# A change to a kernel

A Trainium2 kernel in raw Bass. Each change is traced through the code before it is run; then its result is given, and at the end why.

## The inputs

From the reference program:

~~~python
D_MODEL = 1024
BATCH = 1
SEQ = 512
DEPTH = 2
CHUNK = 64
Q_BLOCK = 128
MIX_WIDTH = D_MODEL
FOX_HEADS = 8
FOX_HEAD_DIM = 64
FOX_WIDTH = FOX_HEADS * FOX_HEAD_DIM
RET_HEADS = 4
RET_HEAD_DIM = 128
RET_WIDTH = RET_HEADS * RET_HEAD_DIM
IN_WIDTH = 3 * FOX_WIDTH + FOX_HEADS + 4 * RET_WIDTH
ROPE_BASE = 10000.0
N_GROUPS = 4
EXPERTS_PER_GROUP = 8
N_EXPERTS = N_GROUPS * EXPERTS_PER_GROUP
TOP_K_INNER = 2
D_EXPERT = D_MODEL // 2
DISPATCH_BLOCK = 128
RMS_EPS = 1e-6
kernel_name = 'hybrid_fox_retnet_hmoe_trunk'
_drawn_inputs = setup_inputs
def setup_inputs(seed: int = 0) -> dict:
    key = jax.random.key(seed)
    ks = jax.random.split(key, 14)
    f32 = jnp.float32
    def nrm(k, shape, scale):
        return jax.random.normal(k, shape, f32) * scale
    return {
        'x': nrm(ks[0], (BATCH, SEQ, D_MODEL), 1.0),
        'norm_mix_w': 1.0 + nrm(ks[1], (DEPTH, D_MODEL), 0.1),
        'w_in': nrm(ks[2], (DEPTH, D_MODEL, IN_WIDTH), D_MODEL ** -0.5),
        'fox_forget_b': jax.random.uniform(ks[3], (DEPTH, FOX_HEADS), f32, 1.0, 3.0),
        'w_out': nrm(ks[4], (DEPTH, MIX_WIDTH, D_MODEL), MIX_WIDTH ** -0.5),
        'norm_ffn_w': 1.0 + nrm(ks[5], (DEPTH, D_MODEL), 0.1),
        'w_router_group': nrm(ks[6], (DEPTH, D_MODEL, N_GROUPS), D_MODEL ** -0.5),
        'b_router_group': nrm(ks[7], (DEPTH, N_GROUPS), 0.01),
        'w_router_expert': nrm(ks[8], (DEPTH, D_MODEL, N_EXPERTS), D_MODEL ** -0.5),
        'b_router_expert': nrm(ks[9], (DEPTH, N_EXPERTS), 0.01),
        'w_expert_gate': nrm(ks[10], (DEPTH, N_EXPERTS, D_MODEL, D_EXPERT), D_MODEL ** -0.5),
        'w_expert_up': nrm(ks[11], (DEPTH, N_EXPERTS, D_MODEL, D_EXPERT), D_MODEL ** -0.5),
        'w_expert_down': nrm(ks[12], (DEPTH, N_EXPERTS, D_EXPERT, D_MODEL), D_EXPERT ** -0.5),
        'norm_final_w': 1.0 + nrm(ks[13], (D_MODEL,), 0.1),
    }
def setup_inputs(seed=0):
    import zlib
    import numpy as np
    out = dict(_drawn_inputs(seed))
    spreads = {}
    factors = {'b_router_group': 3.272}
    for name, (base, spread) in spreads.items():
        noise = np.random.default_rng([zlib.crc32(name.encode()), seed]).standard_normal(out[name].shape)
        drawn = base * np.exp(spread * noise) if base else spread * noise
        out[name] = __import__('jax').numpy.asarray(drawn.astype(out[name].dtype))
    for name, factor in factors.items():
        out[name] = (out[name] * factor).astype(out[name].dtype)
    return out
~~~

## The kernel

This version passes the check below. Parts that the changes do not touch are left out, as marked.

~~~python
import numpy as np
import concourse.bass as bass
from concourse import mybir
from contextlib import ExitStack
F32 = mybir.dt.float32
F32R = mybir.dt.float32r
I32 = mybir.dt.int32
ALU = mybir.AluOpType
ACT = mybir.ActivationFunctionType
AX = mybir.AxisListType
P = 128
DEPTH, T, D = 2, 512, 1024
NT = T // P
KC = D // P
FH, FD = 8, 64
RH, RD = 4, 128
CHUNK = 64
NG, EPG, TOPK = 4, 8, 2
NE = NG * EPG
DE = D // 2
EPS = 1e-6
ROPE_BASE = 10000.0
NEG = -3.0e38
SLOTS = 64
MAXBLK = T // SLOTS
NOV = max(k for k in range(NE * MAXBLK)
          if min(k, NE) * (SLOTS + 1) + max(k - NE, 0) * SLOTS <= T * TOPK)
NCOL = NE + NOV + 1
EXPERT = 2 * KC * DE + (DE // P) * D
RING = 3
SLAB = KC * P
HT0 = 0
KT0 = HT0 + 2 * KC * T
FV0 = EXPERT
RQ0 = FV0 + NT * 512
RK0 = RQ0 + RH * T
RV0 = RK0 + RH * T
RG0 = RV0 + NT * 512
DK0 = RG0 + RH * T
WR0 = 2 * EXPERT
WS0 = WR0 + 3 * SLAB
QT0 = 3 * EXPERT - FH * T
WO0 = WR0
WK0 = RING * EXPERT
MX0 = WK0
PB0 = MX0 + KC * T
PLEN = P * NT * (NT + 1) // 2
PT0 = PB0 + 2 * PLEN
TA0 = PT0 + PLEN
CS0 = TA0 + 2 * T
AREA = CS0 + 2 * T
XN0 = PT0
XG0 = PB0
XT0 = XG0 + 3 * 512
SG0 = XT0 + 512
HH0 = SG0 + 256
HX0 = HH0 + 256
YY0 = HX0 + 256
WB0 = YY0 + 3 * 512
assert WB0 + 512 <= CS0 and DK0 + RH * T <= 2 * EXPERT and KT0 + FH * T <= EXPERT
assert WS0 + 4 * SLAB <= QT0 and WO0 + KC * D <= QT0
YC0 = EXPERT - NT * 2 * D
def pblk(qb):
    return P * qb * (qb + 1) // 2
def tblk(j):
    return sum(T - P * i for i in range(j))
def const_layout():
    parts = [("ident", P), ("mask", P), ("ones", P), ("lower", P), ("slot", P), ("col", NCOL), ("exp", NE),
             ("g", NG), ("o", EPG), ("over", MAXBLK - 1), ("step", MAXBLK - 1), ("blk", NOV),
             ("val", NT * TOPK), ("tok", NT), ("half", 1), ("eps", 1), ("one", 1)]
    at, out = 0, {}
    for name, n in parts:
        out[name] = (at, at + n)
        at += n
    return out, at
CONST, NCONST = const_layout()
# ... lines 77 to 79 left out
    def put(name, v):
        c[:, CONST[name][0]:CONST[name][1]] = v
# ... lines 82 to 111 left out
KINDS = ("fq", "fk", "fv", "rq", "rk", "rv", "rg")
FF_COL = 3 * FH * FD
UNITS = [("ff",)] + [(kind, i) for kind in KINDS for i in range(4)]
COLUMN = {("ff",): FF_COL}
COLUMN.update({(kind, i): 512 * n + P * i + (FH if n >= 3 else 0) for n, kind in enumerate(KINDS) for i in range(4)})
NU = len(UNITS)
# ... lines 118 to 121 left out
        before = UNITS[n - 1]
# ... lines 123 to 154 left out
STEPS = steps()
def banks():
    acc, uses, where = 0, [0] * 8, {}
    for s in STEPS:
        kind = s[0]
        if kind == "S":
            b = 2 + s[2] % 2
        elif kind == "PT":
            b = 4 + s[2] % 2
        elif kind == "PV":
            s = ("O", s[1] // 2)
            b = 6 + s[1] % 2
        elif kind == "RS":
            b = 2 + s[2]
        elif kind == "RV":
            b = 6 + s[1] % 2
        elif kind == "lg":
            s, b = ("lg",), 2
        elif kind == "rank":
            b = 3
        elif kind == "table":
            b = 4
        else:
            b = acc % 2
            acc += 1
# ... lines 180 to 183 left out
WHERE, USES = banks()
def trunk_kernel(nc, x, norm_mix_w, w_in, fox_forget_b, w_out, norm_ffn_w, w_router_group, b_router_group,
                 w_router_expert, b_router_expert, w_expert_gate, w_expert_up, w_expert_down, norm_final_w,
                 const, rope, decay, out):
    with ExitStack() as ctx:
        def sb(name, shape, dt=F32):
            return ctx.enter_context(nc.sbuf_tensor(name, shape, dt))
        def sem(name):
            return ctx.enter_context(nc.semaphore(name))
        rows_dram = nc.dram_tensor("rows", [2 * T, 512], F32, kind="Internal").ap()
        pair_dram = nc.dram_tensor("pairs", [2 * TOPK * T, 512], F32, kind="Internal").ap()
        area = sb("area", [P, AREA])
        area_base = nc.sbuf_base - 4 * AREA
        xres = sb("xres", [P, NT, D])
        kst = sb("kst", [P, NCONST])
        rtw = sb("rtw", [P, DEPTH, KC, NG + NE])
        rtb = sb("rtb", [P, DEPTH, NG + NE])
        nmw = sb("nmw", [P, DEPTH, KC])
        nfw = sb("nfw", [P, DEPTH, KC])
        fgb = sb("fgb", [FH, DEPTH])
        stat = sb("stat", [P, 32])
        rowsum = sb("rowsum", [P, 16])
# ... lines 206 to 212 left out
        ove = sb("ove", [1, NOV], I32)
        def k(name):
            return kst[:, CONST[name][0]:CONST[name][1]]
        def at(start, n, parts=P):
            return area[0:parts, start:start + n]
        def split(name, start, shape):
            return nc.alloc_sbuf_tensor_at(name, [P, *shape], F32R, offset=area_base + 4 * start)
        h_hi = split("h_hi", HT0, [KC, T])
        h_lo = split("h_lo", HT0 + KC * T, [KC, T])
        w_hi = [split(f"w_hi{i}", WS0 + 2 * i * SLAB, [KC, P]) for i in range(2)]
        w_lo = [split(f"w_lo{i}", WS0 + (2 * i + 1) * SLAB, [KC, P]) for i in range(2)]
        qT = at(QT0, FH * T).rearrange("p (h t) -> p h t", h=FH)
        kT = at(KT0, FH * T).rearrange("p (h t) -> p h t", h=FH)
        fv = at(FV0, NT * 512).rearrange("p (t n) -> p t n", t=NT)
        rq = at(RQ0, RH * T).rearrange("p (h t) -> p h t", h=RH)
        rk = at(RK0, RH * T).rearrange("p (h t) -> p h t", h=RH)
        rv = at(RV0, NT * 512).rearrange("p (t n) -> p t n", t=NT)
        rg = at(RG0, RH * T).rearrange("p (h t) -> p h t", h=RH)
        dk = at(DK0, RH * T).rearrange("p (h t) -> p h t", h=RH)
        slab = [at(WR0 + i * SLAB, SLAB).rearrange("p (c n) -> p c n", c=KC) for i in range(3)]
        wo = [at(WO0 + i * KC * 512, KC * 512).rearrange("p (c n) -> p c n", c=KC) for i in range(2)]
        mixed = at(MX0, KC * T).rearrange("p (c t) -> p c t", c=KC)
        xn_mix = at(MX0, NT * D).rearrange("p (t n) -> p t n", t=NT)
        prob = [at(PB0 + i * PLEN, PLEN) for i in range(2)]
        probT = at(PT0, PLEN)
        tmp = [at(TA0 + i * T, T) for i in range(2)]
        cos, sin = at(CS0, T), at(CS0 + T, T)
        hT2 = [at(PB0 + i * D, D).rearrange("p (c t) -> p c t", c=KC) for i in range(2)]
        xn2 = [at(XN0 + i * D, D) for i in range(2)]
# ... lines 242 to 253 left out
        def rt(*shape):
            n = int(np.prod(shape))
            v = at(free[0], n)
            free[0] += n
            if len(shape) == 1:
                return v
            names = "abcd"[:len(shape)]
            return v.rearrange(f"p ({' '.join(names)}) -> p {' '.join(names)}",
                               **{c: s for c, s in zip(names, shape)})
# ... lines 263 to 282 left out
        tabs = rt(3 * NCOL)
        assert free[0] <= PB0
        routing_end = free[0]
        hotR = at(PB0, NT * TOPK * P).rearrange("p (k t s) -> p k t s", t=NT, k=TOPK)
        hotC = at(PB0 + NT * TOPK * P, 3 * NT * TOPK * NCOL).rearrange(
            "p (k t v c) -> p k t v c", t=NT, k=TOPK, v=3)
        assert PB0 + NT * TOPK * (P + 3 * NCOL) <= WB0
        bank = [ctx.enter_context(nc.psum_tensor(f"bank{i}", [P, 512], F32)) for i in range(8)]
        full = [sem(f"bank{i}_full") for i in range(8)]
        freed = [sem(f"bank{i}_free") for i in range(8)]
        s_const, s_small, s_x = sem("const_loaded"), sem("small_loaded"), sem("x_loaded")
        s_slab = [sem(f"slab{i}_loaded") for i in range(3)]
        s_whi, s_wlo = sem("slab_hi_ready"), sem("slab_lo_ready")
        s_hhi = sem("input_hi_ready")
        s_wo = [sem(f"w_out{i}_loaded") for i in range(2)]
        s_decay = sem("decay_loaded")
        s_fz = sem("forget_gate_abs_ready")
        s_fl = sem("forget_gate_ln_ready")
        s_ffc = sem("forget_sums_ready")
        s_kaug = sem("forget_sums_in_keys")
        s_ones = sem("query_ones_set")
# ... lines 304 to 343 left out
        ov = [{n: sem(f"further{l}_{n}") for n in (
            "idx", "gathered", "weights", "xt_full", "xt", "gate_up", "silu", "hidden", "hx_full", "hx",
            "down", "out", "scattered")} for l in range(DEPTH)]
        def result(name, layer):
            b, n = WHERE[name]
            return b, layer * USES[b] + n + 1
        def is_full(eng, name, layer):
            b, n = result(name, layer)
            eng.wait_ge(full[b], n)
        def is_taken(eng, name, layer):
            b, n = result(name, layer)
            eng.wait_ge(freed[b], 2 * n)
        def may_fill(eng, name, layer):
            b, n = result(name, layer)
            if not isinstance(n, int) or n > 1:
                eng.wait_ge(freed[b], 2 * (n - 1))
        block = ctx.enter_context(nc.Block())
        @block.sync
        def _(sp):
            sp.dma_start(kst[:, :], const).then_inc(s_const, 16)
            for t in range(NT):
                sp.dma_start(xres[:, t, :], x[0, t * P:(t + 1) * P, :]).then_inc(s_x, 16)
            for l in range(DEPTH):
                sp.dma_start(nmw[:, l, :], norm_mix_w[l].rearrange("(c p) -> p c", p=P),
                             allow_slow_non_contiguous=True).then_inc(s_small, 16)
                sp.dma_start(nfw[:, l, :], norm_ffn_w[l].rearrange("(c p) -> p c", p=P),
                             allow_slow_non_contiguous=True).then_inc(s_small, 16)
                sp.dma_start(fgb[:, l:l + 1], fox_forget_b[l].rearrange("(h a) -> h a", a=1)).then_inc(s_small, 16)
            for l in range(DEPTH):
                sp.dma_start(rtw[:, l, :, 0:NG], w_router_group[l].rearrange("(c p) n -> p c n", p=P)
                             ).then_inc(s_small, 16)
                sp.dma_start(rtw[:, l, :, NG:], w_router_expert[l].rearrange("(c p) n -> p c n", p=P)
                             ).then_inc(s_small, 16)
                sp.dma_start(rtb[:, l, 0:NG], b_router_group[l:l + 1, :].broadcast_to([P, NG])
                             ).then_inc(s_small, 16)
                sp.dma_start(rtb[:, l, NG:], b_router_expert[l:l + 1, :].broadcast_to([P, NE])
                             ).then_inc(s_small, 16)
            def load_slab(layer, n):
                g = layer * NU + n
                if g >= 3:
                    sp.wait_ge(s_wlo, g - 2)
                c = COLUMN[UNITS[n]]
                sp.dma_start(slab[g % 3], w_in[layer, :, c:c + P].rearrange("(c p) n -> p c n", p=P)
                             ).then_inc(s_slab[g % 3], 16)
            def load_gate_up(layer, e, slot):
                sp.dma_start(wexp[slot][0][:, 0, :, :], w_expert_gate[layer, bass.ds(e, 1), :, :]
                             .rearrange("a (c p) n -> p (a c) n", p=P)).then_inc(s_w[slot][0], 16)
                sp.dma_start(wexp[slot][0][:, 1, :, :], w_expert_up[layer, bass.ds(e, 1), :, :]
                             .rearrange("a (c p) n -> p (a c) n", p=P)).then_inc(s_w[slot][0], 16)
            def load_down(layer, e, slot):
                sp.dma_start(wexp[slot][1], w_expert_down[layer, bass.ds(e, 1), :, :]
                             .rearrange("a (c p) n -> p (a c) n", p=P)).then_inc(s_w[slot][1], 16)
            for layer in range(DEPTH):
                if layer == 0:
                    for n in range(3):
                        load_slab(layer, n)
                    sp.dma_start(at(CS0, 2 * T), rope).then_inc(s_decay, 16)
                if layer > 0:
                    sp.wait_ge(s_yf, layer * NE)
                sp.dma_start(at(DK0, RH * T), decay).then_inc(s_decay, 16)
                sp.wait_ge(s_ffc, layer + 1)
                sp.dma_start(kT[FD:FD + 1, :, :], negc).then_inc(s_kaug, 16)
                for n in range(3, NU):
                    load_slab(layer, n)
                is_full(sp, UNITS[-1], layer)
                for i in range(2):
                    sp.dma_start(wo[i], w_out[layer, :, 512 * i:512 * (i + 1)].rearrange("(c p) n -> p c n", p=P)
                                 ).then_inc(s_wo[i], 16)
                is_full(sp, ("RS", 0, 0), layer)
                load_gate_up(layer, 0, 0)
                load_down(layer, 0, 0)
                sp.wait_ge(s_ret, RH * (layer + 1))
                load_gate_up(layer, 1, 1)
                load_down(layer, 1, 1)
                is_full(sp, ("wo", 3, 1), layer)
                load_gate_up(layer, 2, 2)
                load_down(layer, 2, 2)
                def load_expert(e, slot):
                    sp.wait_ge(s_gu, e + (layer * NE - RING + 1))
                    load_gate_up(layer, e, slot)
                    sp.wait_ge(s_yf, e + (layer * NE - RING + 1))
                    load_down(layer, e, slot)
# ... lines 426 to 436 left out
                        ex = sp.value_load(ove[0:1, bass.ds(j, 1)], min_val=0, max_val=NE - 1)
                        sp.wait_ge(o["idx"], j + 1)
                        sp.dma_start(wexp[0][0][:, 0, :, :], w_expert_gate[layer, bass.ds(ex, 1), :, :]
                                     .rearrange("a (c p) n -> p (a c) n", p=P)).then_inc(o["weights"], 16)
                        sp.dma_start(wexp[0][0][:, 1, :, :], w_expert_up[layer, bass.ds(ex, 1), :, :]
                                     .rearrange("a (c p) n -> p (a c) n", p=P)).then_inc(o["weights"], 16)
                        sp.dma_start(wexp[0][1], w_expert_down[layer, bass.ds(ex, 1), :, :]
                                     .rearrange("a (c p) n -> p (a c) n", p=P)).then_inc(o["weights"], 16)
                if layer + 1 < DEPTH:
                    for n in range(3):
                        load_slab(layer + 1, n)
                sp.wait_ge(s_moe, layer + 1)
                for t in range(NT):
                    src = pair_dram[4 * t * P:4 * (t + 1) * P, :].rearrange("(p a) n -> p (a n)", a=4)
                    sp.dma_start(yc[t], src).then_inc(s_yc[t], 16)
            fw = at(EXPERT, D)
            sp.wait_ge(s_yf, DEPTH * NE)
            sp.dma_start(fw, norm_final_w.rearrange("(a n) -> a n", a=1).broadcast_to([P, D])).then_inc(s_fw, 16)
            for t in range(NT):
                sp.wait_ge(s_fin, t + 1)
                sp.dma_start(out[0, t * P:(t + 1) * P, :], at(MX0 + t * D, D)).then_inc(s_out, 16)
            sp.wait_ge(s_out, 16 * NT)
        @block.gpsimd
        def _(pool):
            for layer in range(DEPTH):
                for n in range(NU):
                    g = layer * NU + n
                    pool.wait_ge(s_whi, g + 1)
                    nc.gpsimd.tensor_tensor(w_lo[g % 2][:, :, :], slab[g % 3], w_hi[g % 2][:, :, :].bitcast(F32),
                                            ALU.subtract).then_inc(s_wlo, 1)
                    if n == 2:
                        pool.wait_ge(s_wlo, g + 1)
                        nc.gpsimd.memset(qT[FD:FD + 1, :, :], 1.0).then_inc(s_ones, 1)
                        pool.wait_ge(s_ones, layer + 1)
                for t in range(NT):
                    pool.wait_ge(s_xn2, layer * NT + t + 1)
                    pool.dma_start(rows_dram[2 * t * P:2 * (t + 1) * P, :].rearrange("(p a) n -> p (a n)", a=2),
                                   xn2[t % 2]).then_inc(s_rows[t % 2], 16)
# ... lines 475 to 477 left out
                def move(e, i):
                    nc.gpsimd.tensor_copy(gcur[:, i:i + 1], gath[:, bass.ds(e, 1)])
                    nc.gpsimd.tensor_copy(scur[:, i:i + 1], scat[:, bass.ds(e, 1)])
                    nc.gpsimd.tensor_copy(wcur[:, i:i + 1], wgt[:, bass.ds(e, 1)]).then_inc(s_idx, 1)
                    pool.wait_ge(s_idx, e + (layer * NE + 1))
                    pool.sem_inc(s_passed, 1)
                    pool.indirect_dma_start(out=xg[i], out_offset=None, in_=rows_dram,
                                            in_offset=bass.IndirectOffsetOnAxis(ap=gcur[:, i:i + 1], axis=0),
                                            bounds_check=2 * T - 1, oob_is_err=False).then_inc(s_gat[i], 16)
                def scatter(e, i):
                    pool.wait_ge(s_y, e + (layer * NE + 1))
                    pool.sem_inc(s_passed, 1)
                    pool.indirect_dma_start(out=pair_dram,
                                            out_offset=bass.IndirectOffsetOnAxis(ap=scur[:, i:i + 1], axis=0),
                                            in_=yy[i], in_offset=None, bounds_check=2 * TOPK * T - 1,
                                            oob_is_err=False).then_inc(s_sc[i], 16)
                for e in range(RING - 1):
                    move(e, e)
                def step(e, i, full_step, turns):
                    if full_step:
                        g = (i + 2) % RING
                        if turns is not None:
                            pool.wait_ge(s_xtf, e + layer * NE)
                            pool.wait_ge(s_sc[g], turns)
                        move(e + 2, g)
                    scatter(e, i)
                def per(i):
                    return len(range(i, NE, RING))
# ... lines 506 to 519 left out
                with pool.Fori(0, NOV) as j:
                    with pool.If(n_more > j):
                        nc.gpsimd.tensor_copy(gcur[:, 3:4], gath[:, bass.ds(j + NE, 1)])
                        nc.gpsimd.tensor_copy(scur[:, 3:4], scat[:, bass.ds(j + NE, 1)])
                        nc.gpsimd.tensor_copy(wcur[:, 3:4], wgt[:, bass.ds(j + NE, 1)]).then_inc(o["idx"], 1)
                        pool.wait_ge(o["idx"], j + 1)
                        pool.sem_inc(s_passed, 1)
# ... lines 527 to 541 left out
        def _(act):
            chain = [0]
            def link(ins):
                chain[0] += 1
                ins.then_inc(s_act, 1)
                act.wait_ge(s_act, chain[0])
            def rstd(src, t, junk, sig):
                link(nc.scalar.activation(junk, src, ACT.Square, accum_out=stat[:, t:t + 1]))
                link(nc.scalar.activation(stat[:, 8 + t:9 + t], stat[:, t:t + 1], ACT.Ln, bias=k("eps"),
                                          scale=1.0 / D))
                nc.scalar.activation(stat[:, 16 + t:17 + t], stat[:, 8 + t:9 + t], ACT.Exp, scale=-0.5
                                     ).then_inc(sig, 1)
            act.wait_ge(s_const, 16)
            for layer in range(DEPTH):
                act.preload_act_table_set("natural_log_exp_and_others")
                def split_slab(n):
                    g = layer * NU + n
                    act.wait_ge(s_slab[g % 3], 16 * (g // 3 + 1))
                    nc.scalar.activation(w_hi[g % 2][:, :, :], slab[g % 3], ACT.Copy).then_inc(s_whi, 1)
                split_slab(0)
                split_slab(1)
                for t in range(NT):
                    if layer == 0:
                        act.wait_ge(s_x, 16 * NT)
                    else:
                        act.wait_ge(s_xready, layer * NT + t + 1)
                    rstd(xres[:, t, :], t, at(PB0, D), s_rstd)
                if layer == 0:
                    act.wait_ge(s_small, 16 * 7 * DEPTH)
                rot = layer * 2 * RH
                gate = layer * RH
                srow = layer * FH * NT
                for s in STEPS:
                    kind = s[0]
                    if s in UNITS and UNITS.index(s) + 2 < NU:
                        is_full(act, s, layer)
                        split_slab(UNITS.index(s) + 2)
                    if kind == "normT":
                        c = s[1]
                        b, n = result(s, layer)
                        is_full(act, s, layer)
                        nc.scalar.activation(h_hi[:, c, :], bank[b][:, :], ACT.Copy,
                                             scale=nmw[:, layer, c:c + 1]).then_inc(s_hhi, 1)
                    elif kind == "ff":
                        act.wait_ge(s_fz, layer + 1)
                        link(nc.scalar.activation(at(TA0 + T, T, FH), at(PB0 + T, T, FH), ACT.Exp, scale=-1.0))
                        nc.scalar.activation(at(PB0 + 2 * T, T, FH), at(TA0 + T, T, FH), ACT.Ln,
                                             bias=k("one")[0:FH, :]).then_inc(s_fl, 1)
                    elif kind == "fq":
                        b, n = result(s, layer)
                        is_full(act, s, layer)
                        for i in range(2):
                            nc.scalar.activation(qT[0:FD, 2 * s[1] + i, :], bank[b][i * FD:(i + 1) * FD, :], ACT.Copy,
                                                 scale=FD ** -0.5).then_inc(freed[b], 1)
                    elif kind in ("fv", "rv"):
                        b, n = result(s, layer)
                        is_full(act, s, layer)
                        if kind == "fv":
                            act.wait_ge(s_kaug, 16 * (layer + 1))
                        else:
                            act.wait_ge(s_rot, rot)
                        nc.scalar.activation(tmp[s[1] % 2], bank[b][:, :], ACT.Copy).then_inc(freed[b], 2)
                    elif kind == "vT":
                        b, n = result(s, layer)
# ... lines 606 to 645 left out
                    elif kind == "PV" and s[1] % 2 and s[2] == NT - 1:
                        m = s[1] // 2
                        b, n = result(("O", m), layer)
                        is_full(act, ("O", m), layer)
                        nc.scalar.activation(mixed[:, m, :], bank[b][:, :], ACT.Copy).then_inc(freed[b], 2)
                    elif kind == "RV":
                        r = s[1]
                        b, n = result(s, layer)
                        is_full(act, s, layer)
                        if r < 2:
                            act.wait_ge(s_gate, gate)
                        else:
                            act.wait_ge(s_ret, layer * RH + r - 1)
                        nc.scalar.activation(tmp[r % 2], bank[b][:, :], ACT.Square).then_inc(s_sq, 1)
                        nc.scalar.activation(probT[:, T * (r % 2):T * (r % 2 + 1)], bank[b][:, :], ACT.Copy
                                             ).then_inc(freed[b], 2)
                    elif kind == "RN":
                        r = s[1]
                        b, n = result(s, layer)
                        is_full(act, s, layer)
                        m = mixed[:, RH + r, :]
                        link(nc.scalar.activation(m, bank[b][:, :], ACT.Ln, bias=k("eps"), scale=1.0 / RD))
                        nc.scalar.activation(m, m, ACT.Exp, scale=-0.5).then_inc(s_rln, 1)
                    elif kind == "wo" and s[2] == 1:
                        t = s[1]
                        act.wait_ge(s_xmid, layer * NT + t + 1)
                        if t >= 2:
                            is_full(act, ("fT", t - 2, 1), layer)
                            act.wait_ge(s_rows[t % 2], 16 * (layer * (NT // 2) + t // 2))
                        rstd(xres[:, t, :], t, xn2[t % 2], s_rstd2)
                act.wait_ge(s_rin, 2 * layer + 1)
                nc.scalar.activation(gs, gs, ACT.Exp).then_inc(s_rexp, 1)
                act.wait_ge(s_rin, 2 * layer + 2)
                nc.scalar.activation(ed, ed, ACT.Exp).then_inc(s_rexp, 1)
                act.preload_act_table_set("silu_and_others")
                act.wait_ge(s_tab, layer + 1)
                def expert(e, i, scattered):
                    act.wait_ge(s_gu, e + (layer * NE + 1))
                    nc.scalar.activation(sg, bank[1][:, 0:256], ACT.Silu).then_inc(s_sg, 1)
                    act.wait_ge(s_yf, e + (layer * NE + 1))
                    act.wait_ge(s_idx, e + (layer * NE + 1))
                    if scattered is not None:
                        act.wait_ge(s_sc[i], scattered)
                    nc.scalar.activation(yy[i], bank[3][:, :], ACT.Copy, scale=wcur[:, i:i + 1]).then_inc(s_y, 1)
                def per(i):
                    return len(range(i, NE, RING))
# ... lines 692 to 701 left out
                with act.Fori(0, NOV) as j:
                    with act.If(n_more > j):
                        act.wait_ge(o["gate_up"], j + 1)
                        nc.scalar.activation(sg, bank[1][:, 0:256], ACT.Silu).then_inc(o["silu"], 1)
                        act.wait_ge(o["down"], j + 1)
                        nc.scalar.activation(yy[0], bank[3][:, :], ACT.Copy, scale=wcur[:, 3:4]).then_inc(o["out"], 1)
            act.preload_act_table_set("natural_log_exp_and_others")
            for t in range(NT):
                act.wait_ge(s_xready, DEPTH * NT + t + 1)
                rstd(xres[:, t, :], t, at(PB0, D), s_rstd)
        @block.vector
        def _(dve):
            chain = [0]
            def link(ins):
                chain[0] += 1
                ins.then_inc(s_dve, 1)
                dve.wait_ge(s_dve, chain[0])
            tt, ts, red = nc.vector.tensor_tensor, nc.vector.tensor_scalar, nc.vector.tensor_reduce
            def ffn_rows(layer, t):
                dve.wait_ge(s_rstd2, layer * NT + t + 1)
                ts(xn2[t % 2], xres[:, t, :], stat[:, 16 + t:17 + t], None, ALU.mult).then_inc(s_xn2, 1)
            def over(v, n):
                return v.unsqueeze(1).broadcast_to([P, n, v.shape[1]])
            def each(v, n):
                return v.unsqueeze(len(v.shape)).broadcast_to([*v.shape, n])
            def first_of(scores, best, index, onehot, scratch, n):
                link(tt(scratch, scores, each(best, n), ALU.is_equal))
                link(tt(scratch, scratch, over(index, NT), ALU.mult))
                link(red(i1, scratch, AX.X, ALU.min))
                link(tt(onehot, over(index, NT), each(i1, n), ALU.is_equal))
            def route(layer):
# ... lines 733 to 739 left out
                link(red(gmax, g_log, AX.X, ALU.max))
                tt(gs, g_log, each(gmax, NG), ALU.subtract).then_inc(s_rin, 1)
                first_of(g_log, gmax, k("g"), og, gf, NG)
                link(tt(em, e_log, each(og, EPG), ALU.mult))
# ... lines 744 to 760 left out
                def picked(i, v):
                    link(tt(rsel, a12.rearrange("p k t g e -> p k t (g e)"), v, ALU.mult))
                    link(red(pick[:, i, :, :], rsel, AX.X, ALU.add))
                    return pick[:, i, :, :].rearrange("p k t -> p (k t)")
# ... lines 765 to 801 left out
                b, n = result(("table",), layer)
                is_full(dve, ("table",), layer)
                val, tok, w_ = (bank[b][:, NCOL * i:NCOL * (i + 1)] for i in range(3))
                link(ts(tabs[:, 0:NCOL], val, 0.0, 1.0e6, ALU.is_equal, ALU.mult))
                link(ts(tabs[:, NCOL:2 * NCOL], val, 2.0, k("half"), ALU.mult, ALU.add))
                link(ts(tabs[:, 2 * NCOL:], tok, 2.0, k("half"), ALU.mult, ALU.add))
                link(tt(gath[:, :], tabs[:, 2 * NCOL:], tabs[:, 0:NCOL], ALU.add))
                link(nc.vector.scalar_tensor_tensor(out=scat[:, :], in0=tabs[:, 0:NCOL], scalar=-2.0,
                                                    in1=tabs[:, NCOL:2 * NCOL], op0=ALU.add, op1=ALU.add))
                nc.vector.tensor_copy(wgt[:, :], w_).then_inc(freed[b], 2)
                is_taken(dve, ("table",), layer)
                dve.sem_inc(s_tab, 1)
            dve.wait_ge(s_const, 16)
            dve.wait_ge(s_x, 16 * NT)
            dve.wait_ge(s_small, 16 * 7 * DEPTH)
            for layer in range(DEPTH):
                for t in range(NT):
                    dve.wait_ge(s_rstd, layer * NT + t + 1)
                    ts(xn_mix[:, t, :], xres[:, t, :], stat[:, 16 + t:17 + t], None, ALU.mult).then_inc(s_xn, 1)
                rot = layer * 2 * RH
                gate = layer * RH
                srow = layer * FH * NT
                for s in STEPS:
                    kind = s[0]
                    if kind == "normT":
                        c = s[1]
                        b, n = result(s, layer)
                        dve.wait_ge(s_hhi, layer * KC + c + 1)
                        nc.vector.scalar_tensor_tensor(out=h_lo[:, c, :], in0=bank[b][:, :],
                                                       scalar=nmw[:, layer, c:c + 1], in1=h_hi[:, c, :].bitcast(F32),
                                                       op0=ALU.mult, op1=ALU.subtract).then_inc(freed[b], 2)
                    elif kind == "ff":
                        b, n = result(s, layer)
                        is_full(dve, s, layer)
                        z, az, ln = at(PB0, T, FH), at(PB0 + T, T, FH), at(PB0 + 2 * T, T, FH)
                        ts(z, bank[b][0:FH, :], fgb[:, layer:layer + 1], None, ALU.add).then_inc(freed[b], 2)
                        is_taken(dve, s, layer)
                        link(ts(at(PB0 + 3 * T, T, FH), z, -1.0, None, ALU.mult))
# ... lines 840 to 925 left out
                def expert(e, last):
                    dve.wait_ge(s_sg, e + (layer * NE + 1))
                    tt(hh, sg, bank[1][:, 256:512], ALU.mult).then_inc(s_h, 1)
                    if not last:
                        take_input(e + 1)
                    dve.wait_ge(s_hxf, e + (layer * NE + 1))
                    nc.vector.tensor_copy(at(HX0, 256), bank[2][:, 0:256]).then_inc(s_hx, 1)
                def take_input(e):
                    dve.wait_ge(s_xtf, e + (layer * NE + 1))
                    tt(at(XT0, 512), bank[0][:, :], at(WB0, 512), ALU.mult).then_inc(s_xt, 1)
# ... lines 936 to 951 left out
                for t in range(NT):
                    dve.wait_ge(s_yc[t], 16 * (layer + 1))
                    link(tt(xres[:, t, :], xres[:, t, :], yc[t][:, 0:D], ALU.add))
                    tt(xres[:, t, :], xres[:, t, :], yc[t][:, D:2 * D], ALU.add).then_inc(s_xready, 1)
                    dve.wait_ge(s_xready, (layer + 1) * NT + t + 1)
            dve.wait_ge(s_fw, 16)
            for t in range(NT):
                dve.wait_ge(s_rstd, DEPTH * NT + t + 1)
                link(ts(at(MX0 + t * D, D), xres[:, t, :], stat[:, 16 + t:17 + t], None, ALU.mult))
                tt(at(MX0 + t * D, D), at(MX0 + t * D, D), at(EXPERT, D), ALU.mult).then_inc(s_fin, 1)
        @block.tensor
        def _(pe):
            mm, tr = nc.tensor.matmul, nc.tensor.transpose
            ident = k("ident")
            pe.wait_ge(s_const, 16)
            for layer in range(DEPTH):
                srow = layer * FH * NT
                for s in STEPS:
                    kind = s[0]
                    if kind in ("PV", "lg"):
                        name = ("O", s[1] // 2) if kind == "PV" else ("lg",)
                        first = s[1] % 2 == 0 and s[2] == 0 if kind == "PV" else s[1] == 0
                    else:
                        name, first = s, True
                    b, n = result(name, layer)
                    o = bank[b]
                    if first:
                        may_fill(pe, name, layer)
                    if kind == "normT":
                        if s[1] == 0:
                            pe.wait_ge(s_xn, NT * (layer + 1))
                        for t in range(NT):
                            last = tr(o[:, P * t:P * (t + 1)], xn_mix[:, t, P * s[1]:P * (s[1] + 1)], ident)
                    elif s in UNITS:
                        g = layer * NU + UNITS.index(s)
                        if kind == "ff":
                            is_taken(pe, ("normT", KC - 2), layer)
                            is_taken(pe, ("normT", KC - 1), layer)
                        pe.wait_ge(s_wlo, g + 1)
                        hi, lo = w_hi[g % 2], w_lo[g % 2]
                        for c in range(KC):
                            mm(o[:, :], hi[:, c, :], h_hi[:, c, :], start=(c == 0), stop=False)
                            mm(o[:, :], hi[:, c, :], h_lo[:, c, :], start=False, stop=False)
                            last = mm(o[:, :], lo[:, c, :], h_hi[:, c, :], start=False, stop=(c == KC - 1))
                    elif kind == "vT":
                        is_taken(pe, s[1:], layer)
                        for t in range(NT):
                            last = tr(o[:, P * t:P * (t + 1)], tmp[s[2] % 2][:, P * t:P * (t + 1)], ident)
                    elif kind == "S":
                        h, qb = s[1], s[2]
                        if h == 0 and qb == 0:
                            pe.wait_ge(s_kaug, 16 * (layer + 1))
                            pe.wait_ge(s_ones, layer + 1)
                            for i in range(4):
                                is_taken(pe, ("fq", i), layer)
                                is_taken(pe, ("fk", i), layer)
                        last = mm(o[:, 0:P * (qb + 1)], qT[0:FD + 1, h, P * qb:P * (qb + 1)],
                                  kT[0:FD + 1, h, 0:P * (qb + 1)], start=True, stop=True)
                    elif kind == "PT":
                        h, j = s[1], s[2]
# ... lines 1012 to 1089 left out
                def input_transpose(e, i, gathered):
                    pe.wait_ge(s_gat[i], gathered)
                    for j in range(4):
                        last = tr(bank[0][:, P * j:P * (j + 1)], xg[i][:, P * j:P * (j + 1)], ident)
                    last.then_inc(s_xtf, 1)
                def gate_up(slot):
                    w = wexp[slot][0]
                    for c in range(KC):
                        for half in range(2):
                            last = mm(bank[1][SLOTS * half:SLOTS * (half + 1), :], xT[:, c % 4, c // 4, :],
                                      w[:, :, c, 256 * half:256 * (half + 1)], start=(c == 0), stop=(c == KC - 1))
                    return last
                def hidden_transpose():
                    for j in range(2):
                        last = tr(bank[2][:, P * j:P * (j + 1)], hh[:, P * j:P * (j + 1)], ident)
                    return last
                def down(slot):
                    w = wexp[slot][1]
                    for c in range(4):
                        for half in range(2):
                            last = mm(bank[3][SLOTS * half:SLOTS * (half + 1), :], hx[:, c % 2, c // 2, :],
                                      w[:, c, 512 * half:512 * (half + 1)], start=(c == 0), stop=(c == 3))
                    return last
                def expert(e, i, loads, next_gathered):
                    g = e + (layer * NE + 1)
                    pe.wait_ge(s_xt, g)
                    pe.wait_ge(s_w[i][0], loads * 2)
                    gate_up(i).then_inc(s_gu, 1)
                    if next_gathered is not None:
                        input_transpose(e + 1, (i + 1) % RING, next_gathered)
                    pe.wait_ge(s_h, g)
                    hidden_transpose().then_inc(s_hxf, 1)
                    pe.wait_ge(s_hx, g)
                    pe.wait_ge(s_w[i][1], loads)
                    down(i).then_inc(s_yf, 1)
                def per(i):
                    return len(range(i, NE, RING))
# ... lines 1127 to 1151 left out
_INS = ["x", "norm_mix_w", "w_in", "fox_forget_b", "w_out", "norm_ffn_w", "w_router_group", "b_router_group",
        "w_router_expert", "b_router_expert", "w_expert_gate", "w_expert_up", "w_expert_down", "norm_final_w"]
def kernel(**inputs):
# ... lines 1155 to 1160 left out
    for name, a in [(n, _np.ascontiguousarray(inputs[n])) for n in _INS] + list(constants().items()):
        arrays[f"in_{name}_dram"] = a
        args[name] = nc.dram_tensor(f"in_{name}_dram", a.shape, _mybir.dt.from_np(a.dtype), kind="ExternalInput").ap()
    args["out"] = nc.dram_tensor("out_dram", (1, T, D), F32, kind="ExternalOutput").ap()
# ... lines 1165 to 1168 left out
~~~

## The check

Each version is built for the chip and then run in the instruction-level simulator with its race detector on. The run must end, and the outputs must be finite and agree with the reference within bounds. A version can fail by a data race, a semaphore race, a deadlock, NaN or inf, wrong values, a read of memory that it has not written, or a refusal by the build. The simulator fills memory that was never written with NaN and refuses most reads of bytes that still belong to an earlier tile.

## Change 1, to the kernel above

~~~diff
--- before.py
+++ after.py
@@ -37,8 +37,9 @@
 RV0 = RK0 + RH * T
 RG0 = RV0 + NT * 512
 DK0 = RG0 + RH * T
+RAW, CUT = 2, 3
 WR0 = 2 * EXPERT
-WS0 = WR0 + 3 * SLAB
+WS0 = WR0 + RAW * SLAB
 QT0 = 3 * EXPERT - FH * T
 WO0 = WR0
 WK0 = RING * EXPERT
@@ -58,7 +59,7 @@
 YY0 = HX0 + 256
 WB0 = YY0 + 3 * 512
 assert WB0 + 512 <= CS0 and DK0 + RH * T <= 2 * EXPERT and KT0 + FH * T <= EXPERT
-assert WS0 + 4 * SLAB <= QT0 and WO0 + KC * D <= QT0
+assert WS0 + 2 * CUT * SLAB <= QT0 and WO0 + KC * D <= QT0
 YC0 = EXPERT - NT * 2 * D
 def pblk(qb):
     return P * qb * (qb + 1) // 2
@@ -163,7 +164,11 @@
             b = 4 + s[2] % 2
         elif kind == "PV":
             s = ("O", s[1] // 2)
-            b = 6 + s[1] % 2
+            b = 6
+        elif kind == "vT":
+            b = 7
+        elif kind == "normT":
+            b = s[1]
         elif kind == "RS":
             b = 2 + s[2]
         elif kind == "RV":
@@ -219,8 +224,8 @@
             return nc.alloc_sbuf_tensor_at(name, [P, *shape], F32R, offset=area_base + 4 * start)
         h_hi = split("h_hi", HT0, [KC, T])
         h_lo = split("h_lo", HT0 + KC * T, [KC, T])
-        w_hi = [split(f"w_hi{i}", WS0 + 2 * i * SLAB, [KC, P]) for i in range(2)]
-        w_lo = [split(f"w_lo{i}", WS0 + (2 * i + 1) * SLAB, [KC, P]) for i in range(2)]
+        w_hi = [split(f"w_hi{i}", WS0 + 2 * i * SLAB, [KC, P]) for i in range(CUT)]
+        w_lo = [split(f"w_lo{i}", WS0 + (2 * i + 1) * SLAB, [KC, P]) for i in range(CUT)]
         qT = at(QT0, FH * T).rearrange("p (h t) -> p h t", h=FH)
         kT = at(KT0, FH * T).rearrange("p (h t) -> p h t", h=FH)
         fv = at(FV0, NT * 512).rearrange("p (t n) -> p t n", t=NT)
@@ -229,7 +234,7 @@
         rv = at(RV0, NT * 512).rearrange("p (t n) -> p t n", t=NT)
         rg = at(RG0, RH * T).rearrange("p (h t) -> p h t", h=RH)
         dk = at(DK0, RH * T).rearrange("p (h t) -> p h t", h=RH)
-        slab = [at(WR0 + i * SLAB, SLAB).rearrange("p (c n) -> p c n", c=KC) for i in range(3)]
+        slab = [at(WR0 + i * SLAB, SLAB).rearrange("p (c n) -> p c n", c=KC) for i in range(RAW)]
         wo = [at(WO0 + i * KC * 512, KC * 512).rearrange("p (c n) -> p c n", c=KC) for i in range(2)]
         mixed = at(MX0, KC * T).rearrange("p (c t) -> p c t", c=KC)
         xn_mix = at(MX0, NT * D).rearrange("p (t n) -> p t n", t=NT)
@@ -290,8 +295,9 @@
         bank = [ctx.enter_context(nc.psum_tensor(f"bank{i}", [P, 512], F32)) for i in range(8)]
         full = [sem(f"bank{i}_full") for i in range(8)]
         freed = [sem(f"bank{i}_free") for i in range(8)]
-        s_const, s_small, s_x = sem("const_loaded"), sem("small_loaded"), sem("x_loaded")
-        s_slab = [sem(f"slab{i}_loaded") for i in range(3)]
+        s_const, s_small = sem("const_loaded"), sem("small_loaded")
+        s_x = [sem(f"x{t}_loaded") for t in range(NT)]
+        s_slab = [sem(f"slab{i}_loaded") for i in range(RAW)]
         s_whi, s_wlo = sem("slab_hi_ready"), sem("slab_lo_ready")
         s_hhi = sem("input_hi_ready")
         s_wo = [sem(f"w_out{i}_loaded") for i in range(2)]
@@ -362,29 +368,14 @@
         def _(sp):
             sp.dma_start(kst[:, :], const).then_inc(s_const, 16)
             for t in range(NT):
-                sp.dma_start(xres[:, t, :], x[0, t * P:(t + 1) * P, :]).then_inc(s_x, 16)
-            for l in range(DEPTH):
-                sp.dma_start(nmw[:, l, :], norm_mix_w[l].rearrange("(c p) -> p c", p=P),
-                             allow_slow_non_contiguous=True).then_inc(s_small, 16)
-                sp.dma_start(nfw[:, l, :], norm_ffn_w[l].rearrange("(c p) -> p c", p=P),
-                             allow_slow_non_contiguous=True).then_inc(s_small, 16)
-                sp.dma_start(fgb[:, l:l + 1], fox_forget_b[l].rearrange("(h a) -> h a", a=1)).then_inc(s_small, 16)
-            for l in range(DEPTH):
-                sp.dma_start(rtw[:, l, :, 0:NG], w_router_group[l].rearrange("(c p) n -> p c n", p=P)
-                             ).then_inc(s_small, 16)
-                sp.dma_start(rtw[:, l, :, NG:], w_router_expert[l].rearrange("(c p) n -> p c n", p=P)
-                             ).then_inc(s_small, 16)
-                sp.dma_start(rtb[:, l, 0:NG], b_router_group[l:l + 1, :].broadcast_to([P, NG])
-                             ).then_inc(s_small, 16)
-                sp.dma_start(rtb[:, l, NG:], b_router_expert[l:l + 1, :].broadcast_to([P, NE])
-                             ).then_inc(s_small, 16)
+                sp.dma_start(xres[:, t, :], x[0, t * P:(t + 1) * P, :]).then_inc(s_x[t], 16)
             def load_slab(layer, n):
                 g = layer * NU + n
-                if g >= 3:
-                    sp.wait_ge(s_wlo, g - 2)
+                if g >= RAW:
+                    sp.wait_ge(s_wlo, g - RAW + 1)
                 c = COLUMN[UNITS[n]]
-                sp.dma_start(slab[g % 3], w_in[layer, :, c:c + P].rearrange("(c p) n -> p c n", p=P)
-                             ).then_inc(s_slab[g % 3], 16)
+                sp.dma_start(slab[g % RAW], w_in[layer, :, c:c + P].rearrange("(c p) n -> p c n", p=P)
+                             ).then_inc(s_slab[g % RAW], 16)
             def load_gate_up(layer, e, slot):
                 sp.dma_start(wexp[slot][0][:, 0, :, :], w_expert_gate[layer, bass.ds(e, 1), :, :]
                              .rearrange("a (c p) n -> p (a c) n", p=P)).then_inc(s_w[slot][0], 16)
@@ -395,15 +386,30 @@
                              .rearrange("a (c p) n -> p (a c) n", p=P)).then_inc(s_w[slot][1], 16)
             for layer in range(DEPTH):
                 if layer == 0:
-                    for n in range(3):
+                    for n in range(RAW):
                         load_slab(layer, n)
+                    for l in range(DEPTH):
+                        sp.dma_start(nmw[:, l, :], norm_mix_w[l].rearrange("(c p) -> p c", p=P),
+                                     allow_slow_non_contiguous=True).then_inc(s_small, 16)
+                        sp.dma_start(nfw[:, l, :], norm_ffn_w[l].rearrange("(c p) -> p c", p=P),
+                                     allow_slow_non_contiguous=True).then_inc(s_small, 16)
+                        sp.dma_start(fgb[:, l:l + 1], fox_forget_b[l].rearrange("(h a) -> h a", a=1)).then_inc(s_small, 16)
+                    for l in range(DEPTH):
+                        sp.dma_start(rtw[:, l, :, 0:NG], w_router_group[l].rearrange("(c p) n -> p c n", p=P)
+                                     ).then_inc(s_small, 16)
+                        sp.dma_start(rtw[:, l, :, NG:], w_router_expert[l].rearrange("(c p) n -> p c n", p=P)
+                                     ).then_inc(s_small, 16)
+                        sp.dma_start(rtb[:, l, 0:NG], b_router_group[l:l + 1, :].broadcast_to([P, NG])
+                                     ).then_inc(s_small, 16)
+                        sp.dma_start(rtb[:, l, NG:], b_router_expert[l:l + 1, :].broadcast_to([P, NE])
+                                     ).then_inc(s_small, 16)
                     sp.dma_start(at(CS0, 2 * T), rope).then_inc(s_decay, 16)
                 if layer > 0:
                     sp.wait_ge(s_yf, layer * NE)
                 sp.dma_start(at(DK0, RH * T), decay).then_inc(s_decay, 16)
                 sp.wait_ge(s_ffc, layer + 1)
                 sp.dma_start(kT[FD:FD + 1, :, :], negc).then_inc(s_kaug, 16)
-                for n in range(3, NU):
+                for n in range(RAW, NU):
                     load_slab(layer, n)
                 is_full(sp, UNITS[-1], layer)
                 for i in range(2):
@@ -443,7 +449,7 @@
                         sp.dma_start(wexp[0][1], w_expert_down[layer, bass.ds(ex, 1), :, :]
                                      .rearrange("a (c p) n -> p (a c) n", p=P)).then_inc(o["weights"], 16)
                 if layer + 1 < DEPTH:
-                    for n in range(3):
+                    for n in range(RAW):
                         load_slab(layer + 1, n)
                 sp.wait_ge(s_moe, layer + 1)
                 for t in range(NT):
@@ -462,7 +468,7 @@
                 for n in range(NU):
                     g = layer * NU + n
                     pool.wait_ge(s_whi, g + 1)
-                    nc.gpsimd.tensor_tensor(w_lo[g % 2][:, :, :], slab[g % 3], w_hi[g % 2][:, :, :].bitcast(F32),
+                    nc.gpsimd.tensor_tensor(w_lo[g % CUT][:, :, :], slab[g % RAW], w_hi[g % CUT][:, :, :].bitcast(F32),
                                             ALU.subtract).then_inc(s_wlo, 1)
                     if n == 2:
                         pool.wait_ge(s_wlo, g + 1)
@@ -556,26 +562,26 @@
                 act.preload_act_table_set("natural_log_exp_and_others")
                 def split_slab(n):
                     g = layer * NU + n
-                    act.wait_ge(s_slab[g % 3], 16 * (g // 3 + 1))
-                    nc.scalar.activation(w_hi[g % 2][:, :, :], slab[g % 3], ACT.Copy).then_inc(s_whi, 1)
-                split_slab(0)
-                split_slab(1)
+                    act.wait_ge(s_slab[g % RAW], 16 * (g // RAW + 1))
+                    nc.scalar.activation(w_hi[g % CUT][:, :, :], slab[g % RAW], ACT.Copy).then_inc(s_whi, 1)
+                if layer > 0:
+                    for n in range(CUT):
+                        split_slab(n)
                 for t in range(NT):
                     if layer == 0:
-                        act.wait_ge(s_x, 16 * NT)
+                        act.wait_ge(s_x[t], 16)
                     else:
                         act.wait_ge(s_xready, layer * NT + t + 1)
                     rstd(xres[:, t, :], t, at(PB0, D), s_rstd)
                 if layer == 0:
+                    for n in range(CUT):
+                        split_slab(n)
                     act.wait_ge(s_small, 16 * 7 * DEPTH)
                 rot = layer * 2 * RH
                 gate = layer * RH
                 srow = layer * FH * NT
                 for s in STEPS:
                     kind = s[0]
-                    if s in UNITS and UNITS.index(s) + 2 < NU:
-                        is_full(act, s, layer)
-                        split_slab(UNITS.index(s) + 2)
                     if kind == "normT":
                         c = s[1]
                         b, n = result(s, layer)
@@ -673,6 +679,9 @@
                             is_full(act, ("fT", t - 2, 1), layer)
                             act.wait_ge(s_rows[t % 2], 16 * (layer * (NT // 2) + t // 2))
                         rstd(xres[:, t, :], t, xn2[t % 2], s_rstd2)
+                    if s in UNITS and UNITS.index(s) + CUT < NU:
+                        is_full(act, s, layer)
+                        split_slab(UNITS.index(s) + CUT)
                 act.wait_ge(s_rin, 2 * layer + 1)
                 nc.scalar.activation(gs, gs, ACT.Exp).then_inc(s_rexp, 1)
                 act.wait_ge(s_rin, 2 * layer + 2)
@@ -812,7 +821,6 @@
                 is_taken(dve, ("table",), layer)
                 dve.sem_inc(s_tab, 1)
             dve.wait_ge(s_const, 16)
-            dve.wait_ge(s_x, 16 * NT)
             dve.wait_ge(s_small, 16 * 7 * DEPTH)
             for layer in range(DEPTH):
                 for t in range(NT):
@@ -985,10 +993,10 @@
                     elif s in UNITS:
                         g = layer * NU + UNITS.index(s)
                         if kind == "ff":
-                            is_taken(pe, ("normT", KC - 2), layer)
-                            is_taken(pe, ("normT", KC - 1), layer)
+                            for c in range(KC):
+                                is_taken(pe, ("normT", c), layer)
                         pe.wait_ge(s_wlo, g + 1)
-                        hi, lo = w_hi[g % 2], w_lo[g % 2]
+                        hi, lo = w_hi[g % CUT], w_lo[g % CUT]
                         for c in range(KC):
                             mm(o[:, :], hi[:, c, :], h_hi[:, c, :], start=(c == 0), stop=False)
                             mm(o[:, :], hi[:, c, :], h_lo[:, c, :], start=False, stop=False)
~~~

### Trace

1. Inventory, in diff order.
 - Constants: `RAW, CUT = 2, 3`; WS0 falls by one slab; the assertion now uses `2 * CUT * SLAB`.
 - `banks()`: O goes to bank 6 only, vT to bank 7, and normT chunk c to bank c.
 - `w_hi`/`w_lo` get three pairs, and `slab` two buffers.
 - `s_x` becomes one semaphore per row tile, and `s_slab` has two entries.
 - SP: the small loads move behind the first slabs. `load_slab` uses modulo RAW and waits on `g - RAW + 1`. All three loops are rewritten in RAW.
 - Pool: the subtraction uses the modulos CUT and RAW.
 - ACT: `split_slab` uses the new modulos, CUT slabs are split in advance, and layer 0 does so after its rstd loop. The later split moves to the end of each step.
 - DVE: the `s_x` wait is removed.
 - PE: ff waits for all eight normT chunks, and `hi, lo` use modulo CUT.

2. Space. EXPERT = 2·8·512 + 4·1024 = 12288 elements, so WR0 = 24576, WS0 = 26624 and QT0 = 36864 − 4096 = 32768. The last lo buffer ends at 26624 + 6·1024 = 32768, which meets `<= QT0` exactly. The area itself does not grow, since AREA does not depend on RAW or CUT. `WO0 + KC * D` is also 32768. Space is settled by the assertion.

3. normT banks. Chunk c uses bank c, for c = 0..7. ACT reads it for h_hi; DVE waits on `s_hhi` at `layer * KC + c + 1`, then reads it for h_lo and adds 2 to `freed[b]`. Does any matmul of ff read h_hi or h_lo early? The old wait named two banks covering all chunks by in-order counting; the new `for c in range(KC): is_taken(pe, ("normT", c), layer)` names every bank. Closed by that loop. The counting lines at the end of `banks()` are left out (180-183); the visible consumers still give 2 per use.

4. Banks 6 and 7. O's first matmul passes through `may_fill`, and its copy to `mixed` adds 2. With only bank 6, head pair m+1 waits for pair m's copy. That is serial but has an exit as long as ACT reaches the copy in step order. The order of the steps is partly left out, so the exact PV interleaving is not visible; no fault follows from the printed lines.

5. Moved `s_x`. ACT waits `s_x[t]` at 16 before `rstd` reads `xres[:, t, :]`. DVE reads the same tile only after `dve.wait_ge(s_rstd, layer * NT + t + 1)`, which ACT signals after that read, so the load is ordered before DVE. One DMA per semaphore with the full 16 is the safe use by the Trainium skill's DMA page, which warns that DMAs sharing a semaphore can mix their partial increments. The removed DVE wait is covered.

6. Moved small loads. There are 3·2 + 4·2 = 14 DMAs, so 224 = `16 * 7 * DEPTH`. ACT reads `nmw` only after its own wait, and DVE waits on the same total at the start. Both remain satisfied, because SP issues these loads with no wait in front: `load_slab(0)` and `load_slab(1)` have g < RAW.

7. Slab reuse. For g = 2, SP waits `s_wlo >= 1`, so pool has read slab 0 (and ACT before it through `s_whi`); the buffer is 2 % 2 = 0. For g = 28 it waits 27. For g = 29 (layer 1, n = 0), it waits 28. Slab semaphore values: g = 0 gives 16, g = 2 gives 32 on `s_slab[0]`. Load g = 2 is issued only after g = 0 was split, so the two never share an in-flight window. Hi/lo reuse: split n+3 follows `is_full(act, s, layer)` for unit n, so PE has finished with buffer g % 3. The reuse itself is sound.

8. Does each `split_slab` have a load that can be issued before it? In layer 0, ACT runs after the rstd loop:
 `for n in range(CUT): split_slab(n)`, that is n = 0, 1, 2.
 - n = 0 waits `s_slab[0] >= 16`, met by load 0.
 - n = 1 waits `s_slab[1] >= 16`, met by load 1.
 - n = 2 waits `s_slab[0] >= 16 * (2 // 2 + 1) = 32`, which needs load 2.
 SP's first loop is `for n in range(RAW)`, so only loads 0 and 1. Load 2 is the first trip of `for n in range(RAW, NU)`.

9. What stands before that loop on SP? The small loads, rope and decay, which need nothing, then `sp.wait_ge(s_ffc, layer + 1)`, i.e. 1, then the `negc` row DMA, then load 2. So load 2 needs "forget_sums_ready" for layer 0. The increment of `s_ffc` is in left-out DVE lines, but its place in the chain is fixed by what is printed: the sums come from the ff unit, whose DVE branch starts with `is_full(dve, s, layer)`, and whose ACT branch waits `s_fz` and produces `s_fl`.

10. Can ff finish while ACT stands at `split_slab(2)`? PE's ff needs every normT chunk taken. DVE takes a chunk only after `dve.wait_ge(s_hhi, c + 1)`, and `s_hhi` comes only from ACT's normT branch inside `for s in STEPS`. ACT has not reached that loop: the three splits stand before it. ACT's Exp and Ln of ff are also inside it. So ACT waits for SP's load 2, SP waits for `s_ffc`, and that waits for ff, which waits for ACT. The cycle closes.

11. Does anything else raise `s_slab[0]` to 32? Its only printed increments are those of `load_slab` with even g; g = 2 is the second. In the kernel before the change, three loads were issued ahead of the `s_ffc` wait and only splits 0 and 1 preceded the steps; split 2 at ff then found its slab. The change turned these numbers round: two loads ahead, three splits ahead. Layer 1 has the same shape: load g = 31 sits behind `s_ffc >= 2`, while ACT's three splits precede even rstd.

12. Remaining engines. Pool processes g = 0 and 1, then waits `s_whi >= 3`, which also depends on split 2. DVE writes `xn_mix` and stops at `s_hhi >= 1`. PE transposes into banks 0..7 freely and stops at the ff wait. None of them can release SP.

13. Weighing. Bank mapping, space and slab reuse show no fault in the printed lines. The cycle of steps 8 to 10 involves no timing: each link is a wait in program order, so it is met on every schedule, in layer 0, before any output is written. The forecast is a deadlock: ACT at `s_slab[0] >= 32`, SP at `s_ffc >= 1`. The one unseen link is the exact line that raises `s_ffc`.

Verdict before the run: it deadlocks (chance of passing: 2 in 100).

### Result

The version deadlocked.

~~~text
DeadlockException: Deadlock detected!
simulate(): machine quiescent with 8 timeline(s) still parked — deadlock:
  Core 0: ACT waits for SP, SP waits for DVE, DVE waits for ACT.
  The program has branches, so an instruction said to be still to come may never run.
  Core 0: ACT is stuck at I-1079 (Activation, kernel.py:566): slab0_loaded (Sem122) is 16 and must be >= 32. SP I-86 (DMACopy, kernel.py:377) would add 16, but comes 1 instruction after I-84, where SP is stuck; 27 more instructions would add to it.
  Core 0: SP is stuck at I-84 (DMACopy, kernel.py:411): forget_sums_ready (Sem132) is 0 and must be >= 1. DVE I-2214 (TensorScalarPtr, kernel.py:854) would add 1, but comes 25 instructions after I-2184, where DVE is stuck; 1 more instruction would add to it.
  Core 0: DVE is stuck at I-2184 (EventSemaphore, just before kernel.py:838): input_hi_ready (Sem126) is 0 and must be >= 1. ACT I-1082 (Activation, kernel.py:589) would add 1, but comes 2 instructions after I-1079, where ACT is stuck; 15 more instructions would add to it.
  Core 0: PL is stuck at I-463 (TensorTensor, kernel.py:471): slab_hi_ready (Sem124) is 2 and must be >= 3. ACT I-1079 (Activation, kernel.py:566) would add 1, but ACT is stuck at it; 55 more instructions would add to it.
  Core 0: PE is stuck at I-3712 (EventSemaphore, just after kernel.py:992): bank0_free (Sem108) is 0 and must be >= 2. ACT I-1111 (Activation, kernel.py:600) would add 1, but comes 18 instructions after I-1079, where ACT is stuc
~~~

## Trying a fix

Steps 8 to 11 found this fault: `slab0_loaded` at 16 of 32 is ACT's `split_slab(2)`, and SP's I-86, load 2, stands behind `forget_sums_ready`. A repair must issue loads RAW to CUT − 1 before the `s_ffc` wait, in both layers; SP's layer body serves both.

~~~diff
--- before.py
+++ after.py
@@ -408,7 +408,9 @@
                     sp.wait_ge(s_yf, layer * NE)
                 sp.dma_start(at(DK0, RH * T), decay).then_inc(s_decay, 16)
+                for n in range(RAW, CUT):
+                    load_slab(layer, n)
                 sp.wait_ge(s_ffc, layer + 1)
                 sp.dma_start(kT[FD:FD + 1, :, :], negc).then_inc(s_kaug, 16)
-                for n in range(RAW, NU):
+                for n in range(CUT, NU):
                     load_slab(layer, n)
                 is_full(sp, UNITS[-1], layer)
~~~

Load 2 now waits only for `s_wlo >= 1`, which needs splits 0 and Pool's subtraction, both free of `s_ffc`. In layer 1, load 31 needs `s_wlo >= 30`, and the `yc` loads are already issued. Split 3 follows ACT's Ln of ff, so load 3 may stay behind `s_ffc`. Buffers and semaphore totals are unchanged. The remaining risk is a second fault, such as in the moved banks or at left-out waits, that the deadlock hid. Chance of passing: 85 in 100.

The patched version passed the check.

The run confirms that load 2 ahead of the `s_ffc` wait lets the whole program end with agreeing outputs; the patched version was not run on a chip. This cures the fault and keeps all of the change; only the `negc` DMA now queues behind load 2. The try's "A repair must issue loads" is too strict: leaving `split_slab(2)` to the end of ACT's ff step, just before split 3, would break the same cycle as far as the printed lines show; that was not run. That load 3 may stay put rested on left-out `s_ffc` lines, which the run bears out.

## Why change 1 failed

The rule comes from the code: a load that an engine waits for must not sit behind a wait that can be met only after this engine has gone on in its own program, whether it raises that semaphore itself or, as DVE does here with `s_ffc`, another engine raises it after needing its later work. A chip would hang too, since each link is a semaphore wait in program order; the Trainium skill's page on debugging hangs lists an unsatisfiable set of waits as a usual cause.

The trace in hindsight. Steps 8 to 10 decided it, and the message confirms their three links and the stops that step 12 gives for Pool and DVE. The place of `s_ffc` in step 9 rested on left-out lines; the message settles it, with DVE I-2214 coming after the stuck I-2184. Step 4's interleaving of O also rested on left-out lines; the patched version's run supports it. Step 11's layer 1 claim follows from the printed lines, but no run reached that deadlock; the patched version mends both layers.

To carry over. When a change alters how many buffers are loaded ahead and how many are consumed ahead, compare the two counts. If more are consumed than loaded, follow the next load's queue back to every wait in front of it and ask whether the consumer must run first to satisfy one.
